# A change to a kernel

A Trainium2 kernel in Tile. Each change is traced through the code before it is run; then its result is given, and at the end why.

## The inputs

From the reference program:

~~~python
D_MODEL = 2048
BATCH = 1
SEQ = 256
DEPTH = 2
N_A_LAYERS = DEPTH // 2
N_B_LAYERS = DEPTH - N_A_LAYERS
EPS = 1e-6
GLA_HEADS = 4
GLA_KEY_DIM = D_MODEL // 2
GLA_VAL_DIM = D_MODEL
GLA_HEAD_K = GLA_KEY_DIM // GLA_HEADS
GLA_HEAD_V = GLA_VAL_DIM // GLA_HEADS
GLA_GATE_RANK = 16
GLA_GATE_NORMALIZER = 16.0
GLA_CHUNK = 64
MOBA_HEADS = 16
MOBA_HEAD_DIM = D_MODEL // MOBA_HEADS
MOBA_BLOCK = 256
MOBA_TOPK = 3
MOBA_Q_CHUNK = 32
REL_BUCKETS = 32
REL_MAX_DISTANCE = 128
FFN_HIDDEN = ((8 * D_MODEL // 3 + 255) // 256) * 256
CONV_WIDTH = 3
kernel_name = "yoco_gla_moba_convffn_t5bias"
_drawn_inputs = setup_inputs
def setup_inputs(seed: int = 0) -> dict:
    key = jax.random.key(seed)
    ks = jax.random.split(key, 21)
    f32 = jnp.float32
    def nrm(k, shape, scale):
        return jax.random.normal(k, shape, f32) * scale
    def gain(k, shape):
        return 1.0 + 0.02 * jax.random.normal(k, shape, f32)
    D, KD, VD, R = D_MODEL, GLA_KEY_DIM, GLA_VAL_DIM, GLA_GATE_RANK
    HD = MOBA_HEADS * MOBA_HEAD_DIM
    F = FFN_HIDDEN
    return {
        "x": nrm(ks[0], (BATCH, SEQ, D), 1.0),
        "gla_norm": gain(ks[1], (N_A_LAYERS, D)),
        "gla_w_in": nrm(ks[2], (N_A_LAYERS, D, 2 * KD + 2 * VD), D ** -0.5),
        "gla_gk_w1": nrm(ks[3], (N_A_LAYERS, D, R), D ** -0.5),
        "gla_gk_w2": nrm(ks[4], (N_A_LAYERS, R, KD), R ** -0.5),
        "gla_gk_b": nrm(ks[5], (N_A_LAYERS, KD), 0.1),
        "gla_o_norm": gain(ks[6], (N_A_LAYERS, GLA_HEAD_V)),
        "gla_w_out": nrm(ks[7], (N_A_LAYERS, VD, D), VD ** -0.5),
        "kv_norm": gain(ks[8], (D,)),
        "kv_w": nrm(ks[9], (D, 2 * HD), D ** -0.5),
        "k_norm_w": gain(ks[10], (MOBA_HEAD_DIM,)),
        "moba_norm": gain(ks[11], (N_B_LAYERS, D)),
        "moba_w_q": nrm(ks[12], (N_B_LAYERS, D, HD), D ** -0.5),
        "moba_q_norm": gain(ks[13], (N_B_LAYERS, MOBA_HEAD_DIM)),
        "moba_w_out": nrm(ks[14], (N_B_LAYERS, HD, D), HD ** -0.5),
        "rel_bias": nrm(ks[15], (REL_BUCKETS, MOBA_HEADS), 0.2),
        "ffn_norm": gain(ks[16], (DEPTH, D)),
        "ffn_w_up": nrm(ks[17], (DEPTH, D, 2 * F), D ** -0.5),
        "ffn_conv_w": nrm(ks[18], (DEPTH, CONV_WIDTH, 2 * F), CONV_WIDTH ** -0.5),
        "ffn_conv_b": nrm(ks[19], (DEPTH, 2 * F), 0.02),
        "ffn_w_down": nrm(ks[20], (DEPTH, F, D), F ** -0.5),
    }
def setup_inputs(seed=0):
    import zlib
    import numpy as np
    out = dict(_drawn_inputs(seed))
    spreads = {}
    factors = {'gla_o_norm': 4.389,
     'kv_norm': 8.0,
     'k_norm_w': 8.0,
     'moba_norm': 8.0,
     'moba_q_norm': 8.0,
     'ffn_norm': 3.051,
     'ffn_conv_b': 3.02,
     'rel_bias': 3.101}
    for name, (base, spread) in spreads.items():
        noise = np.random.default_rng([zlib.crc32(name.encode()), seed]).standard_normal(out[name].shape)
        drawn = base * np.exp(spread * noise) if base else spread * noise
        out[name] = __import__('jax').numpy.asarray(drawn.astype(out[name].dtype))
    for name, factor in factors.items():
        out[name] = (out[name] * factor).astype(out[name].dtype)
    return out
~~~

## The kernel

This version passes the check below. Parts that the changes do not touch are left out, as marked.

~~~python
import math
from contextlib import ExitStack
import concourse.bass as bass
import concourse.tile as tile
from concourse import mybir
from concourse._compat import with_exitstack
F32 = mybir.dt.float32
F32R = mybir.dt.float32r
I32 = mybir.dt.int32
AF = mybir.ActivationFunctionType
OP = mybir.AluOpType
AX = mybir.AxisListType
PSUM = bass.MemoryType.PSUM
DRAM = bass.MemoryType.DRAM
D = 2048
S = 256
KT = D // 128
NP = KT // 2
# ... lines 19 to 23 left out
F = 5632
FT = F // 128
EPS = 1e-6
NEG = -3.0e38
C_GN, C_KVN, C_MN, C_FN, C_ON, C_KN, C_QN, C_CW = 0, 16, 32, 48, 80, 84, 85, 86
C_CB = C_CW + 2 * 3 * 2 * FT
NC_COLS = C_CB + 2 * 2 * FT
# ... lines 31 to 40 stand in the diff
        self.nc, self.raw, self.parts = nc, raw, parts
        self.chunks, self.halves = [], []
        self.tiles, self.split = {}, {}
        self.n_dma = self.n_split = 0
        self.cuts, self.lead = {}, {}
        self.sums, self.slot = {}, None
    def add(self, w, g, cols):
        for c0 in range(0, cols, 2048):
            n = min(2048, cols - c0)
            for o in range(0, n, 1024):
                self.halves.append((len(self.chunks), o, "plain"))
            self.chunks.append((w, g, c0, n))
    def add_quads(self, w, g, order):
        for i, (_, seven) in enumerate(order):
            c = len(self.chunks)
            self.halves += ([(c, 0, "b11"), (c, 1024, "wide"), (c, 0, "t13"), (c, 0, "t24")] if seven else
                            [(c, 0, "wide"), (c, 1024, "wide")])
            self.chunks.append((w, g, 2048 * i, 2048))
    def _dma(self, upto):
        while self.n_dma < min(upto, len(self.chunks)):
            w, g, c0, n = self.chunks[self.n_dma]
            t = self.raw.tile([128, 2048], F32, name="wraw")
            for a, b in self.cuts.get(self.n_dma, ((0, n),)):
                rows = w[g, 128 * c0:128 * (c0 + n)].rearrange("(p c) -> p c", p=128)
                self.nc.sync.dma_start(t[:, a:b], rows[:, a:b])
# ... lines 66 to 69 left out
    def _sums(self, c):
        V, src = self.nc.vector, self.tiles[c]
# ... lines 72 to 75 left out
        self.sums[c] = {"t13": t13, "t24": t24}
    def prefetch(self, i):
        nc = self.nc
        while self.n_split < len(self.halves):
# ... lines 80 to 84 left out
            for c_, _, kind_ in self.halves[n:n + 3]:
                if kind_ == "b11" and c_ not in self.sums:
                    self._dma(c_ + 1)
                    self._sums(c_)
            src = self.sums[c][kind] if kind in ("t13", "t24") else self.tiles[c][:, o:o + 1024]
            if kind == "b11":
                src = src[:, :512]
# ... lines 92 to 96 left out
            for a, b in ((0, 512), (512, 1024)) if n == 0 else ((0, src.shape[1]),):
                nc.scalar.copy(hi[:, a:b], src[:, a:b])
                nc.vector.tensor_sub(lo[:, a:b], src[:, a:b], hi[:, a:b].bitcast(F32))
            self.split[n] = (hi, lo)
            self.n_split += 1
            if kind == "t24":
                del self.sums[c]
            if kind == "wide" and o == 1024 or kind == "plain" and (
                    self.n_split == len(self.halves) or self.halves[self.n_split][0] != c):
                del self.tiles[c]
                self._dma(c + 4)
    def get(self, i):
# ... lines 109 to 115 stand in the diff
    keep = ctx.enter_context(tc.tile_pool(name="keep", bufs=1))
    big = ctx.enter_context(tc.tile_pool(name="big", bufs=34))
    raw = ctx.enter_context(tc.tile_pool(name="raw", bufs=3))
    parts = ctx.enter_context(tc.tile_pool(name="parts", bufs=3))
    tmp = ctx.enter_context(tc.tile_pool(name="tmp", bufs=6))
    small = ctx.enter_context(tc.tile_pool(name="small", bufs=2))
    acc_ps = ctx.enter_context(tc.tile_pool(name="acc_ps", bufs=3, space=PSUM))
    mis_ps = ctx.enter_context(tc.tile_pool(name="mis_ps", bufs=2, space=PSUM))
    dram = ctx.enter_context(tc.tile_pool(name="dram", bufs=1, space=DRAM))
    def slot(shape, dt, name):
        return big.tile(shape, dt, name=name, tag="slot")
    def temp(name, shape=(128, 2, S), dt=F32):
# ... lines 128 to 155 stand in the diff
    def load_x(p):
        for i in range(2) if p == 0 else (slice(0, 2),):
            nc.sync.dma_start(h[p][:, i], xT[p].rearrange("a (b c) -> a b c", b=2)[:, i])
    ws.cuts = {0: ((0, 512), (512, 1024), (1024, 1536), (1536, 2048)), 1: ((0, 1024), (1024, 2048))}
    for p, at in ((0, (0, 0)), (1, (0, 512)), (2, (0, 1024)), (3, (1, 0)), (4, (1, 1024)), (5, (2, 0)), (6, (2, 0)),
                  (7, (3, 0))):
        ws.lead.setdefault(at, []).append(lambda p=p: load_x(p))
    w1f = slot([128, KT, 16], F32, "w1f")
    w2s = slot([17, KD], F32, "w2s")
    def load_rest():
        nc.sync.dma_start(w1f.rearrange("a b c -> a (b c)"), w1p)
# ... lines 167 to 193 stand in the diff
        y = temp("rs_y", shape)
        A.activation(y, m, AF.Ln)
        A.activation(y, y, AF.Exp, scale=-0.5)
        u = temp("rs_u", shape)
        A.activation(u, y, AF.Square)
        V.tensor_mul(u, u, m)
        V.tensor_scalar(u, u, -0.5, 1.5, op0=OP.mult, op1=OP.add)
        V.tensor_mul(dst, y, u)
    def spread_sum(ps, sq):
        halves_ = temp("sum_parts", dt=F32R)
# ... lines 204 to 219 stand in the diff
        later.append((cur[0] + steps, job))
    def step():
        due = [job for at, job in later if at <= cur[0]]
        later[:] = [(at, job) for at, job in later if at > cur[0]]
        for job in due:
            job()
        halves_ = ws.get(cur[0])
        cur[0] += 1
        return halves_
    def gemm(xs, kts):
        ps = acc_ps.tile([128, 2, 512], F32, name="acc")
        for q0 in range(0, kts, 4):
            hi, lo = step()
            order = [(k, b) for k in range(4) for b in range(2)]
            for k, b in sorted(order, key=lambda kb: kb[1]) if q0 == kts - 4 else order:
                kt = q0 + k
                x = xs(kt)
                c = k * 256 + b * 128
                T.matmul(ps[:, b, :], hi[:, c:c + 128], x, start=kt == 0, stop=False)
                T.matmul(ps[:, b, :S], lo[:, c:c + 128], x[:, :S], start=False, stop=kt == kts - 1)
        ws.prefetch(cur[0])
        return ps
    def gemm_tok(xs):
        ps = acc_ps.tile([128, 2, 512], F32, name="acc")
        for q0 in range(0, KT, 2):
            hi, lo = step()
            for k in range(2):
                kt = q0 + k
                x = xs(kt)
                wh, wl = hi[:, k * 512:(k + 1) * 512], lo[:, k * 512:(k + 1) * 512]
                for t in range(2):
                    xh, xl = x[:, 128 * t:128 * t + 128], x[:, S + 128 * t:S + 128 * t + 128]
                    T.matmul(ps[:, t, :], xh, wh, start=kt == 0, stop=False)
                    T.matmul(ps[:, t, :], xh, wl, start=False, stop=False)
                    T.matmul(ps[:, t, :], xl, wh, start=False, stop=kt == KT - 1)
        ws.prefetch(cur[0])
        return ps
    def rows(xs):
        return lambda kt: xs[kt // 2][:, kt % 2, :]
    def both(ps, name):
        t = temp(name)
        A.copy(t, ps[:, :, S:])
        V.tensor_add(t, t, ps[:, :, :S])
# ... lines 263 to 299 stand in the diff
        A.activation(v[1], ps[:, 1, :], AF.Copy, scale=r1)
    def mix(out_, v, n, ph, pl, p1):
        vh, vl = v[0][:, 0, n:n + 128], v[0][:, 1, n:n + 128]
        T.matmul(out_, vh, ph, start=True, stop=False)
        T.matmul(out_, vh, pl, start=False, stop=False)
        T.matmul(out_, vl, ph, start=False, stop=False)
        T.matmul(out_[:, 128:], v[1][:, n:n + 128], p1, start=False, stop=True)
# ... lines 307 to 320 left out
    def gate_rank():
        zps = bank("z", (128, 512))
        for kt in range(KT):
            T.matmul(zps, w1s[kt // 8][:, kt % 8, :], xs(kt), start=kt == 0, stop=kt == KT - 1)
# ... lines 325 to 361 left out
        ps = gemm_tok(xs)
        after((10, 3, 0, 0)[hd], lambda hd=hd, ps=ps: v_out(vg[hd], ps, nrm))
# ... lines 364 to 368 left out
    for hd in range(GH):
        ps = gemm(xs, KT)
        rstd = nrm.rstd
# ... lines 372 to 380 left out
        A.activation(eb, b, AF.Exp, scale=-1.0)
# ... lines 382 to 397 left out
    def gla_scores(hd):
        ke, qk = kie[hd], qq[hd]
        sp = bank("sT", (128, 384))
        jobs = [(0, 64, lambda a: ke[:, a, 0, 0, :], 0), (64, 128, lambda a: ke[:, a, 0, 1, :], 64),
                (128, 256, lambda a: qk[:, a, 384:512], 256),
                (256, 320, lambda a: ke[:, a, 1, 0, :], 128), (320, 384, lambda a: ke[:, a, 1, 1, :], 192)]
        for c0, c1, lhs, q0 in jobs:
            for a in range(2):
                T.matmul(sp[:, c0:c1], lhs(a), qk[:, a, q0:q0 + c1 - c0], start=a == 0, stop=a == 1)
        at = att[:, hd % 2, :]
        for c0 in (0, 256):
# ... lines 409 to 411 left out
    def gla_values(hd):
        at, v = att[:, hd % 2, :], vg[hd]
        o = slot([128, 4, S], F32, "o")
        sq = slot([128, 4, S], F32, "osq")
        for c in range(2):
            op = bank("oT", (128, 2, S))
            for i in range(2):
                n = (2 * c + i) * 128
                mix(op[:, i, :], v, n, attr[:, hd % 2, 0], attr[:, hd % 2, 1], at[:, 256:384])
            A.copy(o[:, 2 * c:2 * c + 2, :], op)
            A.activation(sq[:, 2 * c:2 * c + 2, :], op, AF.Square)
        V.tensor_add(sq[:, 0:2, :], sq[:, 0:2, :], sq[:, 2:4, :])
        V.tensor_add(sq[:, 0, :], sq[:, 0, :], sq[:, 1, :])
        heads[hd]["o"], heads[hd]["sq"] = o, sq
    def gla_norm(hd):
        sq = heads[hd].pop("sq")
        rp = bank("sum_o", (128, S))
        spread_sum(rp, sq[:, 0, :])
        r = rstd_o[:, hd, :]
        rsqrt(r, rp, 1.0 / HV, (128, S))
        heads[hd]["r"] = r
    for hd in range(GH):
        ps = gemm(xs, KT)
        q = both(ps, "q")
        V.scalar_tensor_tensor(q, q, 1.0 / 16.0, bc(rstd), op0=OP.mult, op1=OP.mult)
        eb = temp("eb")
        A.activation(eb, bcum[hd], AF.Exp)
        qk = qq[hd]
        V.tensor_mul(qk[:, :, :S], q, eb)
        A.copy(qk[:, :, 256:320], qk[:, :, 128:192])
# ... lines 442 to 448 stand in the diff
            g = both(ps, "g")
            V.tensor_mul(g, g, bc(rstd))
            A.activation(g, g, AF.Silu)
            V.tensor_mul(g, g, bc(heads[hd]["r"]))
            for i in range(2):
                V.scalar_tensor_tensor(g[:, i, :], heads[hd]["o"][:, 2 * c + i, :], col(C_ON + 2 * c + i),
# ... lines 455 to 487 stand in the diff
        for j in range(FT):
            ps = gemm(xs, KT)
            t = both(ps, "up")
            V.tensor_mul(t, t, bc(nrm.rstd))
            au = temp("au")
            for i in range(2):
                n = i * FT + j
                A.activation(au[:, i, :], t[:, i, :], AF.Identity, bias=col(cb + n),
                             scale=col(cw + 2 * 2 * FT + n))
                V.scalar_tensor_tensor(au[:, i, 1:], t[:, i, :S - 1], col(cw + 2 * FT + n), au[:, i, 1:],
                                       op0=OP.mult, op1=OP.add)
                V.scalar_tensor_tensor(au[:, i, 2:], t[:, i, :S - 2], col(cw + n), au[:, i, 2:],
                                       op0=OP.mult, op1=OP.add)
            A.activation(au[:, 0, :], au[:, 0, :], AF.Silu)
            V.tensor_mul(au[:, 0, :], au[:, 0, :], au[:, 1, :])
            if j % 2 == 0:
                hid.append(slot([128, 2, 2 * S], F32R, "hid"))
# ... lines 505 to 522 stand in the diff
            for k, seven in order:
                for n in ((1, 5, 7, 6, 4, 3, 2) if seven else (2, 3, 4, 8, 2, 3, 4, 8)):
                    left[n] += 3
            begun = set()
            def prod(n, x, w, f):
                hi, lo = (t[:, 512 * f:512 * f + 512] for t in w)
                if n not in p:
                    two = acc_ps.tile([128, 2, 512], F32, name="acc")
                    p.update({n: two[:, 0], {1: 6, 5: 7}[n]: two[:, 1]})
                for xp, wp in ((x[0], hi), (x[0], lo), (x[1], hi)):
                    left[n] -= 1
# ... lines 534 to 540 stand in the diff
            last = max(i for i, (k, seven) in enumerate(order) if seven)
            for i, (k, seven) in enumerate(order):
                for job in todo.get(i, ()):
                    job()
                if seven:
                    prod(1, part(k, 0, 0), step(), 0)
                    w = step()
                    prod(3, comb(k, 3), w, 0)
                    prod(2, part(k, 1, 0), w, 1)
                    w = step()
                    prod(5, comb(k, 0), w, 0)
                    prod(7, comb(k, 2), w, 1)
                    w = step()
                    prod(6, comb(k, 1), w, 0)
                    prod(4, part(k, 1, 1), w, 1)
# ... lines 556 to 657 stand in the diff
        oh = slot([32, 384], F32, "oh")
        rl = small.tile([32, MH], F32, name="rl", bufs=1)
        nc.gpsimd.dma_start(oh, onehot)
        nc.gpsimd.dma_start(rl, rel)
        bp = bank("biasrow", (MH, 384))
        T.matmul(bp, rl, oh, start=True, stop=True)
        brow = temp("brow", (MH, 384))
        A.copy(brow, bp)
        V.memset(brow[:, 0:127], NEG)
        bscr = dram.tile([MH, 384], F32, name="bscr")
        nc.gpsimd.dma_start(bscr, brow)
        for g in range(4):
            t = slot([128, 4, S], F32, "bias")
            s = bscr[:]
            nc.gpsimd.dma_start(t, bass.AP(tensor=s.tensor, offset=s.offset + 4 * g * 384,
                                           ap=[[1, 128], [384, 4], [1, S]]))
            bias.append(t)
# ... lines 675 to 681 stand in the diff
        V.tensor_reduce(ss, sq.rearrange("p t (h d) -> p (t h) d", d=128), axis=AX.X, op=OP.add)
        V.tensor_scalar(ss, ss, 1.0 / 128, EPS, op0=OP.mult, op1=OP.add)
        rr = small.tile([128, 8], F32, name="rr")
        nc.gpsimd.tensor_tensor(rr, ss, mhalf, op=OP.pow)
# ... lines 686 to 688 left out
    def features(t_, c, f, scale, c0):
        tp = bank("tr", (128, 2, S))
        for i in range(2):
            for t in range(2):
                T.transpose(tp[:, i, 128 * t:128 * t + 128],
                            t_[:, t, (2 * c + i) * 128:(2 * c + i + 1) * 128], ident)
        whole, halves_ = f[0][:, 2 * c:2 * c + 2, :], f[1][c]
        A.activation(whole, tp[:, :, :128], AF.Copy, scale=scale)
        hi, lo = halves_[:, :, 0, :], halves_[:, :, 1, :]
        A.activation(hi, tp[:, :, c0:], AF.Copy, scale=scale)
        V.scalar_tensor_tensor(lo, tp[:, :, c0:], scale, hi.bitcast(F32), op0=OP.mult, op1=OP.subtract)
    qf, kf, ox = [], [], []
    pts = [None] * MH
    p0s, p1s = [], []
    def softmax(hd):
        (q0, q1), (k0, k1) = qf[hd // 4], kf[hd // 4]
        q1, k1 = q1[hd // 2 % 2][:, hd % 2], k1[hd // 2 % 2][:, hd % 2]
        sp = bank("s", (128, 384))
        T.matmul(sp[:, 0:128], q0[:, hd % 4, :], k0[:, hd % 4, :], start=True, stop=True)
        for i, (a, b) in enumerate(((0, 0), (0, 1), (1, 0))):
            T.matmul(sp[:, 128:384], q1[:, a, :], k1[:, b, :], start=i == 0, stop=i == 2)
        s = temp("s", (128, 384))
        st = small.tile([128, 4], F32, name="st")
        bt = bias[hd // 4][:, hd % 4, :]
        for t, (c0, c1) in enumerate(((0, 128), (128, 384))):
            n = c1 - c0
            rev = bass.AP(tensor=bt.tensor, offset=bt.offset + n - 1, ap=[bt.ap[0], [-1, n]])
            V.tensor_tensor_reduce(s[:, c0:c1], sp[:, c0:c1], rev, -1.0, 3.0e38, OP.add, OP.min,
                                   st[:, t:t + 1])
            A.activation(s[:, c0:c1], s[:, c0:c1], AF.Exp, bias=st[:, t:t + 1], scale=-1.0,
                         accum_out=st[:, 2 + t:3 + t])
        V.reciprocal(st[:, 2:4], st[:, 2:4])
        for t, (c0, c1) in enumerate(((0, 128), (128, 384))):
            V.tensor_scalar(s[:, c0:c1], s[:, c0:c1], st[:, 2 + t:3 + t], None, op0=OP.mult)
        pts[hd] = s
    def turn(hd):
        s = pts[hd]
        tp = bank("pT", (128, 384))
        for c in range(3):
            T.transpose(tp[:, 128 * c:128 * c + 128], s[:, 128 * c:128 * c + 128], ident)
        if hd % 8 == 0:
            p1s.append(slot([128, 8, 128], F32, "p1"))
        if hd % 2 == 0:
# ... lines 732 to 739 stand in the diff
            mix(op[:, i, :], v, (hd % 4) * 128, p0[:, 0], p0[:, 1], p1s[hd // 8][:, hd % 8])
        o = slot([128, 2, 2 * S], F32R, "ox")
        split(o[:, :, :S], o[:, :, S:], op)
# ... lines 743 to 750 stand in the diff
        t_ = head_norm(ps, "q")
        if g % 2 == 0:
            q8 = slot([128, 8, 128], F32, "q0")
        q1 = slot([128, 4, 2, 128], F32R, "q1")
        f = (q8[:, g % 2 * 4:g % 2 * 4 + 4], (q1[:, 0:2], q1[:, 2:4]))
        qf.append(f)
        for c in range(2):
            after(3 + c, lambda t_=t_, c=c, f=f: features(t_, c, f, 1.0, 128))
    xs = rows(xkv)
    for g in range(4):
        ps = gemm_tok(xs)
# ... lines 762 to 765 left out
        kf.append(f)
        for c in range(2):
            after(3 + c, lambda t_=t_, c=c, f=f: features(t_, c, f, kqw, 0))
        for i in range(4):
            after(5 + i, lambda i=i, g=g: softmax(4 * g + i))
            after(7 + i, lambda i=i, g=g: turn(4 * g + i))
    for g in range(4):
        ps = gemm_tok(xs)
        if g % 2 == 0:
            vm1 = slot([128, 2, 512], F32, "vm1")
        v = (slot([128, 2, 512], F32R, "vm0"), vm1[:, g % 2, :])
        v_out(v, ps, n_q)
# ... lines 778 to 787 stand in the diff
    g, _, n = w.shape
    full = n // 2048 * 2048
    body = w[:, :, :full].reshape(g, 128, full // 2048, 2048).transpose(0, 2, 1, 3).reshape(g, -1)
    return np.ascontiguousarray(np.concatenate([body, w[:, :, full:].reshape(g, -1)], axis=1))
def _groups(w, width):
    k, n = w.shape
    return _chunks(w.reshape(k // 128, 128, n // width, width).transpose(2, 1, 0, 3)
                   .reshape(n // width, 128, -1))
def _quads(w, orders):
    import numpy as np
    k, n = w.shape
    q = w.reshape(k // 256, 2, 128, n // 1024, 2, 512).transpose(3, 2, 0, 1, 4, 5)
    q = np.stack([q[..., 0, 0, :], q[..., 0, 1, :], q[..., 1, 1, :], q[..., 1, 0, :]], axis=3)
    q = np.stack([q[g][:, [k for k, _ in order]] for g, order in enumerate(orders)])
    return _chunks(q.reshape(n // 1024, 128, -1))
def _pairs(w):
    k, n = w.shape
    j = n // 256
    return _chunks(w.reshape(k // 128, 128, 2, j, 128).transpose(3, 1, 0, 2, 4).reshape(j, 128, -1))
def _buckets():
    import numpy as np
    d = np.arange(256)
    big = 16 + (np.log(np.maximum(d, 1).astype(np.float32) / np.float32(16))
                / np.float32(math.log(8.0)) * np.float32(16)).astype(np.int32)
    b = np.where(d < 16, d, np.minimum(big, 31))
    oh = np.zeros((32, 384), np.float32)
    oh[b, 127 + d] = 1.0
    return oh
def kernel(**inputs):
    import numpy as np
    import concourse.bacc as bacc
    from concourse.bass_utils import run_bass_kernel_spmd
    a = {k: np.asarray(v) for k, v in inputs.items()}
    def cols(v):
        return np.ascontiguousarray(v.reshape(-1, 128).T)
    def slab(t):
        return np.ascontiguousarray(t.reshape(NP, 2, 128, S).transpose(0, 2, 1, 3)).reshape(NP, 128, 2 * S)
    cst = np.concatenate(
        [cols(a["gla_norm"][0]), cols(a["kv_norm"]), cols(a["moba_norm"][0]), cols(a["ffn_norm"][0]),
         cols(a["ffn_norm"][1]), cols(a["gla_o_norm"][0]), cols(a["k_norm_w"]), cols(a["moba_q_norm"][0])]
        + [cols(a["ffn_conv_w"][l]) for l in range(2)] + [cols(a["ffn_conv_b"][l]) for l in range(2)], axis=1)
    win = a["gla_w_in"][0]
    i = np.arange(128)
    msk = np.concatenate([np.eye(128, dtype=np.float32),
# ... lines 832 to 837 stand in the diff
        "w2a": np.ascontiguousarray(np.concatenate([a["gla_gk_w2"][0], a["gla_gk_b"]], axis=0)),
        "w_k": _groups(win[:, KD:2 * KD], 256),
# ... lines 840 to 854 stand in the diff
    nc = bacc.Bacc("TRN2", target_bir_lowering=False, num_devices=1)
    args = [nc.dram_tensor(n, v.shape, mybir.dt.from_np(v.dtype), kind="ExternalInput").ap()
            for n, v in arrays.items()]
    args.append(nc.dram_tensor("out_0_dram", (2, 128, D), F32, kind="ExternalOutput").ap())
    with tile.TileContext(nc, schedule_with_timeline_sim=True) as tc:
        trunk(tc, *args)
    r = run_bass_kernel_spmd(nc, [arrays], core_ids=[0])
    y = np.asarray(r.results[0]["out_0_dram"])
    return np.ascontiguousarray(y.reshape(1, S, D))
~~~

## The check

Each version is built for the chip and then run in the instruction-level simulator with its race detector on. The run must end, and the outputs must be finite and agree with the reference within bounds. A version can fail by a data race, a semaphore race, a deadlock, NaN or inf, wrong values, a read of memory that it has not written, or a refusal by the build. The simulator fills memory that was never written with NaN and refuses most reads of bytes that still belong to an earlier tile. Tile gives a tile its slot at its first write; tiles of one tag take their slots in the order in which the code first writes them, while other ready work may be reordered; a deadlock over slots is found when the kernel is built. The race detector takes semaphore waits and drains, with what follows from them, as order. Queue order serves between TensorE's matmuls and transposes, except in the row-tile case below; on another engine it does not order a compute instruction's write after an earlier compute instruction's read, whatever the distance. It also counts as data races, when nothing orders them, two engines on one PSUM bank and 32-partition quadrant, reads included; two matmuls from different row tiles of one tiling mode into one bank and quadrant; and two Pool instructions in which different Q7 cores both read or both write the same 16 partitions, the cores being counted from each operand's start partition. A wait on an engine's compute instruction covers its earlier compute instructions. Most reads of SBUF or PSUM bytes last written under another tensor's name are refused, padding included.

## Change 1, to the kernel above

~~~diff
--- before.py
+++ after.py
@@ -31,10 +31,14 @@
 def _order(text):
     return [(int(k.rstrip("+")), k.endswith("+")) for k in text.split()]
 EARLY = (1, 3, 5, 7)
-ORDERS = [[_order("0 2 4 1+ 6 3+ 8 5+ 10 7+ 12 16 9+ 14 11+ 17 13+ 18 15+ 19 20 21"),
-           _order("0 2 4 6 8 10 1+ 12 3+ 14 5+ 16 7+ 17 9+ 18 11+ 19 13+ 20 15+ 21")],
-          [_order("0 2 4 1+ 6 3+ 8 5+ 10 7+ 12 16 9+ 14 11+ 17 13+ 18 15+ 19 20 21"),
-           _order("0 1+ 2 3+ 4 5+ 6 7+ 8 16 9+ 10 11+ 12 17 13+ 14 15+ 18 19 20 21")]]
+ORDERS = {
+    "go": [_order("0 1+ 2 3+ 4 5+ 6 7"), _order("0 2 4 1+ 6 3+ 5 7")],
+    "dn0": [_order("0 2 4 1+ 6 3+ 8 5+ 10 7+ 12 16 9+ 14 11+ 17 13+ 18 15+ 19 20 21"),
+            _order("0 2 4 6 8 1+ 10 3+ 12 5+ 14 7+ 16 9+ 17 11+ 18 13+ 19 15+ 20 21")],
+    "mo": [_order("0 2 4 1+ 5 3+ 6 7"), _order("0 2 4 1+ 6 3+ 5 7")],
+    "dn1": [_order("0 2 4 1+ 6 3+ 8 5+ 10 7+ 12 16 9+ 14 11+ 17 13+ 18 15+ 19 20 21"),
+            _order("0 1+ 2 3+ 4 5+ 6 7+ 8 16 9+ 10 11+ 12 17 13+ 14 15+ 18 19 20 21")],
+}
 class WeightStream:
     AHEAD = 2
     def __init__(self, nc, raw, parts):
@@ -109,7 +113,7 @@
         self.prefetch(i)
         return self.split.pop(i)
 @with_exitstack
-def trunk(ctx: ExitStack, tc: tile.TileContext, xT, cst, msk, w1p, w2a, w_k, w_qa, w_v, w_g, w_go,
+def trunk(ctx: ExitStack, tc: tile.TileContext, xT, x_tok, cst, msk, w1p, w2a, w_k, w_qa, w_v, w_g, w_go,
           w_up0, w_dn0, w_kk, w_kv, w_mq, w_mo, w_up1, w_dn1, rel, onehot, out):
     nc = tc.nc
     V, A, T = nc.vector, nc.scalar, nc.tensor
@@ -128,28 +132,30 @@
         return tmp.tile(list(shape), dt, name=name, tag="temp")
     def bank(name, shape):
         return mis_ps.tile(list(shape), F32, name=name, tag="bank")
+    def acc_pair():
+        two = acc_ps.tile([128, 2, 512], F32, name="acc")
+        return [two[:, i].rearrange("p (a b) -> p a b", a=2) for i in range(2)]
     ws = WeightStream(nc, raw, parts)
-    plan = [(w_v, 4, 8192), (w_k, 4, 4096), (w_qa, 4, 4096), (w_g, 8, 4096), (w_go, 8, 4096),
-            (w_up0, FT, 4096), (w_dn0, 2, None),
-            (w_mq, 4, 8192), (w_kk, 4, 8192), (w_kv, 4, 8192), (w_mo, 8, 4096),
-            (w_up1, FT, 4096), (w_dn1, 2, None)]
+    plan = [(w_v, 4, 8192), (w_k, 4, 4096), (w_qa, 4, 4096), (w_g, 8, 4096), (w_go, "go", None),
+            (w_up0, FT, 4096), (w_dn0, "dn0", None),
+            (w_mq, 4, 8192), (w_kk, 4, 8192), (w_kv, 4, 8192), (w_mo, "mo", None),
+            (w_up1, FT, 4096), (w_dn1, "dn1", None)]
     for w, groups, cols in plan:
+        if cols is None:
+            for g, order in enumerate(ORDERS[groups]):
+                ws.add_quads(w, g, order)
+            continue
         for g in range(groups):
-            if cols:
-                ws.add(w, g, cols)
-            else:
-                ws.add_quads(w, g, ORDERS[int(w is w_dn1)][g])
+            ws.add(w, g, cols)
     ws.slot = slot
     hs = [slot([128, 2, 2, S], F32, f"h{p}") for p in range(NP // 2)]
     h = [hs[p // 2][:, p % 2] for p in range(NP)]
     cs = keep.tile([128, NC_COLS], F32, name="cs")
     mk = keep.tile([128, 256], F32, name="mk")
     ones = keep.tile([128, 128], F32R, name="ones")
-    one = keep.tile([128, 1], F32, name="one")
     kqw = keep.tile([128, 1], F32, name="kqw")
     mhalf = keep.tile([128, 8], F32, name="mhalf")
     V.memset(ones.bitcast(F32), 1.0)
-    V.memset(one, 1.0)
     A.preload_act_table_set("natural_log_exp_and_others")
     V.memset(mhalf, -0.5)
     A.dma_start(cs[:, :C_CW], cst[:, :C_CW])
@@ -167,27 +173,24 @@
         nc.sync.dma_start(w2s, w2a)
         nc.sync.dma_start(cs[:, C_CW:], cst[:, C_CW:])
         nc.sync.dma_start(mk, msk)
+        for c in range(4):
+            xt.append(slot([128, 2, 512], F32, "xt"))
+            nc.sync.dma_start(xt[c], x_tok[:, :, 512 * c:512 * c + 512].rearrange("t p f -> p t f"))
+    xt = []
     ws.lead[5, 0] = [load_rest]
     ws._dma(3)
     ident = mk[:, 0:128]
     tri = mk[:, 128:256].bitcast(I32)
     def col(c):
         return cs[:, c:c + 1]
-    def make_xw(p, c, name):
+    def make_xw(p, c, name, src):
         x = slot([128, 2, 2 * S], F32R, name)
         for i in range(2):
             n = col(c + 2 * p + i)
-            A.activation(x[:, i, :S], h[p][:, i, :], AF.Copy, scale=n)
-            V.scalar_tensor_tensor(x[:, i, S:], h[p][:, i, :], n, x[:, i, :S].bitcast(F32),
+            A.activation(x[:, i, :S], src[:, i, :], AF.Copy, scale=n)
+            V.scalar_tensor_tensor(x[:, i, S:], src[:, i, :], n, x[:, i, :S].bitcast(F32),
                                    op0=OP.mult, op1=OP.subtract)
         return x
-    def add_squares(p, acc):
-        if p == 0:
-            A.activation(acc, h[p], AF.Square)
-        else:
-            sq = temp("hsq")
-            A.activation(sq, h[p], AF.Square)
-            V.tensor_add(acc, acc, sq)
     def rsqrt(dst, src, scale, shape):
         m = temp("rs_m", shape)
         V.tensor_scalar(m, src, scale, EPS, op0=OP.mult, op1=OP.add)
@@ -204,16 +207,6 @@
         split(halves_[:, 0], halves_[:, 1], sq)
         for i in range(2):
             T.matmul(ps, ones, halves_[:, i], start=i == 0, stop=i == 1)
-    def token_rstd(acc, columns):
-        ps = bank("sum_h", (128, S + 2))
-        V.tensor_add(acc[:, 0], acc[:, 0], acc[:, 1])
-        spread_sum(ps[:, :S], acc[:, 0])
-        for t in range(2 if columns else 0):
-            T.matmul(ps[:, S + t:S + t + 1], acc[:, 0, 128 * t:128 * t + 128], one, start=True, stop=True)
-        n = S + 2 if columns else S
-        r = small.tile([128, S + 2], F32, name="rstd_h")
-        rsqrt(r[:, :n], ps[:, :n], 1.0 / D, (128, n))
-        return r
     cur = [0]
     later = []
     def after(steps, job):
@@ -263,37 +256,47 @@
         return t
     def bc(r):
         return r[:, None, :S].to_broadcast([128, 2, S])
-    def residual(ps, p):
-        V.tensor_add(h[p], h[p], ps[:, :, S:])
-        V.tensor_add(h[p], h[p], ps[:, :, :S])
     def split(dst_hi, dst_lo, src):
         A.copy(dst_hi, src)
         V.tensor_sub(dst_lo, src, dst_hi.bitcast(F32))
     class Norm:
-        def __init__(self, c, name, columns=False):
-            self.c, self.name, self.columns, self.xs = c, name, columns, []
-            self.acc = keep.tile([128, 2, S], F32, name="acc_sq", tag="acc_sq")
-        def operand(self, p):
-            self.xs.append(make_xw(p, self.c, self.name))
-        def feed(self, p):
-            self.operand(p)
-            add_squares(p, self.acc)
+        def __init__(self, c, name, along=False):
+            self.c, self.name, self.along, self.xs = c, name, along, []
+            self.ss = small.tile([128, 2, 4], F32, name="ss_n")
+        def operand(self, p, src):
+            self.xs.append(make_xw(p, self.c, self.name, src))
+        def square(self, t, c, src):
+            A.activation(temp("junk", (128, 512)), src, AF.Square, accum_out=self.ss[:, t, c:c + 1])
         def close(self):
-            self.rstd = token_rstd(self.acc, self.columns)
-    nrm = Norm(C_GN, "xw", True)
+            m = small.tile([128, 2], F32, name="m_n")
+            self.col = small.tile([128, 2], F32, name="col_n")
+            V.tensor_reduce(m, self.ss, axis=AX.X, op=OP.add)
+            V.tensor_scalar(m, m, 1.0 / D, EPS, op0=OP.mult, op1=OP.add)
+            nc.gpsimd.tensor_tensor(self.col, m, mhalf[:, :2], op=OP.pow)
+        def spread(self):
+            d = temp("diag", (128, 2, 128))
+            for t in range(2):
+                V.tensor_scalar(d[:, t], ident, self.col[:, t:t + 1], None, op0=OP.mult)
+            ps = bank("row", (128, S))
+            spread_sum(ps, d.rearrange("p a b -> p (a b)"))
+            self.rstd = small.tile([128, S], F32, name="rstd_h")
+            A.copy(self.rstd, ps)
+    nrm = Norm(C_GN, "xw")
     for p in range(2):
-        nrm.operand(p)
+        nrm.operand(p, h[p])
     for p in range(2, NP):
-        after(p - 1, lambda p=p: nrm.operand(p))
-    for p in range(NP):
-        after(8 + p, lambda p=p: add_squares(p, nrm.acc))
-    after(17, nrm.close)
+        after(p - 1, lambda p=p: nrm.operand(p, h[p]))
+    for c in range(4):
+        for t in range(2):
+            after(8 + 2 * c + t, lambda c=c, t=t: nrm.square(t, c, xt[c][:, t]))
+    after(16, nrm.close)
+    after(17, nrm.spread)
     xs = rows(nrm.xs)
     vg0 = [slot([128, 2, 512], F32R, f"vg0{hd}") for hd in range(GH)]
     vg1 = [slot([128, 2, 512], F32, f"vg1{i}") for i in range(2)]
     vg = [(vg0[hd], vg1[hd // 2][:, hd % 2, :]) for hd in range(GH)]
     def v_out(v, ps, n):
-        r0, r1 = (n.rstd[:, S + t:S + t + 1] for t in range(2))
+        r0, r1 = (n.col[:, t:t + 1] for t in range(2))
         A.activation(v[0][:, 0, :], ps[:, 0, :], AF.Copy, scale=r0)
         V.scalar_tensor_tensor(v[0][:, 1, :], ps[:, 0, :], r0, v[0][:, 0, :].bitcast(F32),
                                op0=OP.mult, op1=OP.subtract)
@@ -442,7 +445,23 @@
         V.tensor_mul(qk[:, :, 320:384], qk[:, :, 192:256], dec[hd][:, :, 2:3].to_broadcast([128, 2, 64]))
         for lag, job in ((2, gla_scores), (4, gla_values), (6, gla_norm)):
             after(lag, lambda job=job, hd=hd: job(hd))
-    go = []
+    def combine(k, halves_, into):
+        (a0, a1), (b0, b1) = halves_
+        t = temp("comb", (128, 4, 128))
+        V.tensor_add(t[:, 0], a1, b1)
+        V.tensor_sub(t[:, 1], t[:, 0], a0)
+        V.tensor_sub(t[:, 2], a0, a1)
+        V.tensor_sub(t[:, 3], b0, t[:, 1])
+        c = slot([128, 4, 2, 128], F32R, "comb")
+        split(c[:, :, 0], c[:, :, 1], t)
+        into[k] = c
+    def combine_parts(k, xs, into):
+        t = temp("whole")
+        V.tensor_add(t, xs[k][:, :, :S], xs[k][:, :, S:])
+        combine(k, [(t[:, i, :128], t[:, i, 128:]) for i in range(2)], into)
+    def sevens(name):
+        return {k for order in ORDERS[name] for k, seven in order if seven}
+    go, go_sums = [], {}
     for hd in range(GH):
         for c in range(2):
             ps = gemm(xs, KT)
@@ -455,33 +474,12 @@
                                        g[:, i, :], op0=OP.mult, op1=OP.mult)
             gx = slot([128, 2, 2 * S], F32R, "go")
             split(gx[:, :, :S], gx[:, :, S:], g)
+            if len(go) in sevens("go"):
+                combine(len(go), [(g[:, i, :128], g[:, i, 128:]) for i in range(2)], go_sums)
             go.append(gx)
-    def project(xs, kts, norms):
-        for p in range(NP):
-            ps = gemm(xs, kts)
-            residual(ps, p)
-            for n in norms:
-                n.feed(p)
-        for n in norms:
-            after(2, n.close)
-    def combine(k, halves_):
-        (a0, a1), (b0, b1) = halves_
-        t = temp("comb", (128, 4, 128))
-        V.tensor_add(t[:, 0], a1, b1)
-        V.tensor_sub(t[:, 1], t[:, 0], a0)
-        V.tensor_sub(t[:, 2], a0, a1)
-        V.tensor_sub(t[:, 3], b0, t[:, 1])
-        c = slot([128, 4, 2, 128], F32R, "comb")
-        split(c[:, :, 0], c[:, :, 1], t)
-        combos[k] = c
-    combos = {}
-    def combine_parts(k, hid):
-        t = temp("whole")
-        V.tensor_add(t, hid[k][:, :, :S], hid[k][:, :, S:])
-        combine(k, [(t[:, i, :128], t[:, i, 128:]) for i in range(2)])
     def ffn(layer, nrm, then):
         xs = rows(nrm.xs)
-        hid = []
+        hid, sums = [], {}
         whole = [None, None]
         cw = C_CW + layer * 3 * 2 * FT
         cb = C_CB + layer * 2 * FT
@@ -505,18 +503,15 @@
             split(hid[-1][:, j % 2, :S], hid[-1][:, j % 2, S:], au[:, 0, :])
             whole[j % 2] = (au[:, 0, :128], au[:, 0, 128:])
             if j % 2 and j // 2 in EARLY:
-                combine(j // 2, whole)
-        then(hid)
-    def down(layer, hid, ready, jobs):
-        def late(k):
-            return lambda: combine_parts(k, hid)
-        done = set(EARLY)
-        for b, order in enumerate(ORDERS[layer]):
-            new = [k for k, seven in order if seven and k not in done]
-            done |= set(new)
-            todo = dict(jobs.get(b, {}))
+                combine(j // 2, whole, sums)
+        then(hid, sums)
+    def down(name, xs, combos, res, done, jobs):
+        for b, order in enumerate(ORDERS[name]):
+            new = [k for k, seven in order if seven and k not in combos]
+            todo = dict(jobs if b else {})
             for i, k in enumerate(new):
-                todo.setdefault(2 + 2 * i, []).append(late(k))
+                todo.setdefault(2 * i if name == "mo" else 2 + 2 * i, []).append(
+                    lambda k=k: combine_parts(k, xs, combos))
             low = acc_ps.tile([128, 2, 512], F32, name="acc")
             p = {2: low[:, 0], 3: low[:, 1], 4: bank("p4", (128, 512)), 8: bank("p8", (128, 512))}
             left = dict.fromkeys(range(1, 9), 0)
@@ -534,7 +529,7 @@
                     T.matmul(p[n], xp, wp, start=n not in begun, stop=left[n] == 0)
                     begun.add(n)
             def part(k, i, t):
-                x = hid[k][:, i, 128 * t:]
+                x = xs[k][:, i, 128 * t:]
                 return x[:, :128], x[:, S:S + 128]
             def comb(k, f):
                 return combos[k][:, f, 0], combos[k][:, f, 1]
@@ -556,102 +551,73 @@
                 else:
                     for a in range(2):
                         w = step()
-                        for n, t, f in ((2, 0, a), (3, 0, 1 - a), (4, 1, a), (8, 1, 1 - a)):
+                        for n, t, f in ((2, 0, a), (4, 1, a), (3, 0, 1 - a), (8, 1, 1 - a)):
                             prod(n, part(k, a, t), w, f)
                 if i == last:
-                    sums = ready(b, p)
+                    r = [temp(f"c{n}", (128, 512)) for n in range(4)]
+                    A.copy(r[0], p[1])
+                    V.tensor_add(r[1], r[0], p[6])
+                    V.tensor_add(r[2], r[1], p[7])
+                    V.tensor_add(r[1], r[1], p[5])
+                    V.tensor_add(r[3], r[2], p[5])
+                    for n in range(4):
+                        nc.gpsimd.dma_start(r[n], res(n // 2, 2 * b + n % 2), accum_op=OP.add)
             ws.prefetch(cur[0])
-            sums(b, p)
-    def u_sums(p, r):
-        u3 = temp("u3", (128, 512))
-        if r is None:
-            r = [temp(f"c{i}", (128, 512)) for i in (0, 1)] + [u3, temp("c3", (128, 512))]
-            A.copy(r[0], p[1])
-            V.tensor_add(r[1], r[0], p[6])
-            V.tensor_add(u3, r[1], p[7])
-            V.tensor_add(r[1], r[1], p[5])
-            V.tensor_add(r[3], u3, p[5])
-            return r
-        u2 = temp("u2", (128, 512))
-        A.copy(u2, p[1])
-        V.tensor_add(r[0], r[0], p[1])
-        V.tensor_add(u2, u2, p[6])
-        V.tensor_add(u3, u2, p[7])
-        V.tensor_add(u2, u2, p[5])
-        V.tensor_add(r[1], r[1], u2)
-        V.tensor_add(r[2], r[2], u3)
-        V.tensor_add(r[3], r[3], u3)
-        V.tensor_add(r[3], r[3], p[5])
-        return r
-    hscr = dram.tile([2, 128, D], F32, name="hscr")
-    def turn_h(c, t):
-        tp = bank("hT", (128, 512))
-        for i in range(4):
-            T.transpose(tp[:, 128 * i:128 * i + 128], h[2 * c + i // 2][:, i % 2, 128 * t:128 * t + 128], ident)
-        x = temp("hT", (128, 512))
-        A.copy(x, tp)
-        nc.gpsimd.dma_start(hscr[t, :, 512 * c:512 * c + 512], x)
-    def last_down(hid):
-        def ready(b, p):
-            r = []
-            for t in range(2):
-                for c in range(2):
-                    x = temp("res", (128, 512))
-                    nc.gpsimd.dma_start(x, hscr[t, :, 1024 * b + 512 * c:1024 * b + 512 * c + 512])
-                    r.append(x)
-            u_sums(p, r)
-            def end(b, p):
-                for x, n, t, c in zip(r, (2, 3, 4, 8), (0, 0, 1, 1), (0, 1, 0, 1)):
-                    V.tensor_add(x, x, p[n])
-                    c0 = 1024 * b + 512 * c
-                    (A if n == 8 else nc.sync).dma_start(out[t, :, c0:c0 + 512], x)
-            return end
-        down(1, hid, ready, {})
-    hspill = dram.tile([NP, 128, 2 * S], F32, name="hspill")
-    def park(p):
-        nc.gpsimd.dma_start(hspill[p], h[p].rearrange("a b c -> a (b c)"))
-    def first_down(hid, nrm):
-        blocks = {}
-        def ready(b, p):
-            blocks[b] = r = u_sums(p, None)
-            def end(b, p):
-                for x, n in zip(r, (2, 3, 4, 8)):
-                    V.tensor_add(x, x, p[n])
-            return end
+            for n, i in ((0, 2), (2, 4), (1, 3), (3, 8)):
+                V.tensor_add(r[n], r[n], p[i])
+                done(n // 2, 2 * b + n % 2, r[n])
+    def scratch(name):
+        t = dram.tile([2, 128, D], F32, name=name)
+        return lambda a, c: t[a, :, 512 * c:512 * c + 512]
+    def onward(nrm, keep_row, parked=None):
+        sums = {}
+        def done(t, c, x):
+            sums[t, c] = x
+            nc.gpsimd.dma_start(keep_row(t, c), x)
+            nrm.square(t, c, x)
         def back(q, where):
-            r = blocks[q // 4]
             tp = where()
-            c, i0 = q % 4 // 2, q % 2 * 2
             for i in range(2):
                 for t in range(2):
-                    T.transpose(tp[:, i, 128 * t:128 * t + 128],
-                                r[2 * t + c][:, 128 * (i0 + i):128 * (i0 + i) + 128], ident)
-            V.tensor_add(h[q], h[q], tp)
-            nrm.feed(q)
-        def load_back(m):
-            hs[m] = slot([128, 2, 2, S], F32, "h")
-            for q in (2 * m, 2 * m + 1):
-                h[q] = hs[m][:, q % 2]
-                nc.gpsimd.dma_start(h[q], hspill[q].rearrange("a (b c) -> a b c", b=2))
+                    f = 128 * (q % 2 * 2 + i)
+                    T.transpose(tp[:, i, 128 * t:128 * t + 128], sums[t, q // 2][:, f:f + 128], ident)
+            nrm.operand(q, tp)
+            if parked is not None:
+                x = temp("hf")
+                A.copy(x, tp)
+                nc.gpsimd.dma_start(parked[q], x.rearrange("a b c -> a (b c)"))
         pair = []
         def in_acc():
             if not pair:
-                two = acc_ps.tile([128, 2, 512], F32, name="acc")
-                pair.extend(two[:, i].rearrange("p (a b) -> p a b", a=2) for i in range(2))
+                pair.extend(acc_pair())
             return pair.pop(0)
-        jobs = {3 + q: [lambda q=q: back(q, in_acc)] for q in range(4)}
-        for m, i in enumerate((1, 2, 15, 16)):
-            jobs.setdefault(i, []).append(lambda m=m: load_back(m))
-        down(0, hid, ready, {1: jobs})
+        def in_bank():
+            return bank("hf", (128, 2, S))
+        return done, back, in_acc, in_bank
+    def middle(name, xs, combos, res, nrm, keep_row, at, feature_major, parked=None):
+        done, back, in_acc, in_bank = onward(nrm, keep_row, parked)
+        jobs = {}
+        for q, i in enumerate(at):
+            jobs.setdefault(i, []).append(lambda q=q: back(q, in_acc))
+        down(name, xs, combos, res, done, jobs)
         for q in range(4, NP):
-            after(1 + (q - 4) // 2, lambda q=q: back(q, lambda: bank("hf", (128, 2, S))))
-        after(5, nrm.close)
+            after(1 if feature_major else 1 + (q - 4) // 2,
+                  lambda q=q: back(q, in_acc if feature_major and q < 6 else in_bank))
+        after(2, nrm.close)
+        if feature_major:
+            after(3, nrm.spread)
+    rows1, rows2, rows3 = scratch("rows1"), scratch("rows2"), scratch("rows3")
+    hspill = dram.tile([NP, 128, 2 * S], F32, name="hspill")
+    def from_input(t, c):
+        return x_tok[t, :, 512 * c:512 * c + 512]
+    def last_down(hid, sums):
+        def done(t, c, x):
+            (A if t and c % 2 else nc.sync).dma_start(out[t, :, 512 * c:512 * c + 512], x)
+        down("dn1", hid, sums, rows3, done, {})
     n_ffn = Norm(C_FN, "xw")
-    project(rows(go), KT, [n_ffn])
-    for p in range(NP):
-        after(6 + 2 * p, lambda p=p: park(p))
-    n_q = Norm(C_MN, "xw", True)
-    ffn(0, n_ffn, lambda hid: first_down(hid, n_q))
+    middle("go", go, go_sums, from_input, n_ffn, rows1, (1, 1, 2, 2), True)
+    n_q = Norm(C_MN, "xw")
+    ffn(0, n_ffn, lambda hid, sums: middle("dn0", hid, sums, rows1, n_q, rows2, (2, 2, 3, 4), False, hspill))
     V.scalar_tensor_tensor(kqw, col(C_KN), 128.0 ** -0.5, col(C_QN), op0=OP.mult, op1=OP.mult)
     bias = []
     def bias_rows():
@@ -675,7 +641,7 @@
     def head_norm(ps, name):
         t_, sq = slot([128, 2, 512], F32, name), slot([128, 2, 512], F32, "hsq")
         for t in range(2):
-            r = n_q.rstd[:, S + t:S + t + 1]
+            r = n_q.col[:, t:t + 1]
             A.activation(sq[:, t, :], ps[:, t, :], AF.Square, scale=r)
             A.activation(t_[:, t, :], ps[:, t, :], AF.Copy, scale=r)
         ss = small.tile([128, 8], F32, name="ss")
@@ -732,8 +698,13 @@
             p0s.append(slot([128, 2, 2, S], F32R, "p0"))
         split(p0s[-1][:, hd % 2, 0], p0s[-1][:, hd % 2, 1], tp[:, :256])
         A.copy(p1s[-1][:, hd % 8], tp[:, 256:])
+    lent = []
     def values(v, p):
-        op = bank("o", (128, 2, S))
+        if p < 6:
+            op = bank("o", (128, 2, S))
+        else:
+            lent[:] = lent or acc_pair()
+            op = lent.pop(0)
         for i in range(2):
             hd = 2 * p + i
             p0 = p0s[p][:, i]
@@ -743,8 +714,15 @@
         ox.append(o)
     xkv = []
     after(1, bias_rows)
+    hf = []
+    def fetch(m):
+        hf.append(slot([128, 2, 2, S], F32, "hf"))
+        for q in (0, 1):
+            nc.gpsimd.dma_start(hf[m][:, q], hspill[2 * m + q].rearrange("a (b c) -> a b c", b=2))
+    for m in range(NP // 2):
+        after(18 + m, lambda m=m: fetch(m))
     for p in range(NP):
-        after(26 + p, lambda p=p: xkv.append(make_xw(p, C_KVN, "xkv")))
+        after(26 + p, lambda p=p: xkv.append(make_xw(p, C_KVN, "xkv", hf[p // 2][:, p % 2])))
     xs = rows(n_q.xs)
     for g in range(4):
         ps = gemm_tok(xs)
@@ -778,10 +756,7 @@
         for c in range(2):
             after(1 + c, lambda v=v, p=2 * g + c: values(v, p))
     n_ffn = Norm(C_FN + KT, "xw")
-    project(rows(ox), KT, [n_ffn])
-    for c in range(4):
-        for t in range(2):
-            after(6 + 2 * (2 * c + t), lambda c=c, t=t: turn_h(c, t))
+    middle("mo", ox, {}, rows2, n_ffn, rows3, (1, 1, 2, 2), True)
     ffn(1, n_ffn, last_down)
 def _chunks(w):
     import numpy as np
@@ -832,6 +807,7 @@
                           (i[None, :] >= i[:, None]).astype(np.float32)], axis=1)
     arrays = {
         "xT": slab(np.ascontiguousarray(a["x"][0].T)),
+        "x_tok": np.ascontiguousarray(a["x"][0].reshape(2, 128, D)),
         "cst": np.ascontiguousarray(cst),
         "msk": np.ascontiguousarray(msk),
         "w1p": np.ascontiguousarray(a["gla_gk_w1"][0].reshape(KT, 128, 16).transpose(1, 0, 2)).reshape(128, -1),
@@ -840,15 +816,15 @@
         "w_qa": _groups(win[:, :KD], 256),
         "w_v": _groups(win[:, 2 * KD:2 * KD + VD], 512),
         "w_g": _groups(win[:, 2 * KD + VD:], 256),
-        "w_go": _groups(a["gla_w_out"][0], 256),
+        "w_go": _quads(a["gla_w_out"][0], ORDERS["go"]),
         "w_up0": _pairs(a["ffn_w_up"][0]),
-        "w_dn0": _quads(a["ffn_w_down"][0], ORDERS[0]),
+        "w_dn0": _quads(a["ffn_w_down"][0], ORDERS["dn0"]),
         "w_kk": _groups(a["kv_w"][:, :D], 512),
         "w_kv": _groups(a["kv_w"][:, D:], 512),
         "w_mq": _groups(a["moba_w_q"][0], 512),
-        "w_mo": _groups(a["moba_w_out"][0], 256),
+        "w_mo": _quads(a["moba_w_out"][0], ORDERS["mo"]),
         "w_up1": _pairs(a["ffn_w_up"][1]),
-        "w_dn1": _quads(a["ffn_w_down"][1], ORDERS[1]),
+        "w_dn1": _quads(a["ffn_w_down"][1], ORDERS["dn1"]),
         "rel": np.ascontiguousarray(a["rel_bias"]),
         "onehot": _buckets(),
     }
~~~

### Trace

1. Hunks, in order.
- ORDERS becomes a dict with new "go" and "mo" lists and a changed dn0[1].
- `trunk` gains `x_tok`. `acc_pair` takes one `acc` tile (two banks). The plan sends w_go and w_mo through `add_quads`. `one` goes.
- `load_rest` loads four `xt` slots. `make_xw` takes `src`. `add_squares`, `token_rstd` and `residual` go.
- `Norm` now uses `ss_n`, `m_n`, `col_n` (small), `junk` and `diag` (temp) and bank `row`.
- `combine` takes `into`. The g loop makes combos 1, 3 and 5.
- `down` is general: r in four temps, an accumulating gpsimd DMA, then p2/p4/p3/p8 added. The plain product order changes.
- `onward`/`middle` replace `project`, `park`, `load_back` and `turn_h`. DRAM tiles are rows1, rows2, rows3 and hspill.
- `values` for p 6 and 7 borrows an acc pair. `fetch` fills `hf`. The host adds `x_tok` and new quad layouts.

2. Orders and weights. "go"[0] holds 0,1,2,3,4,5,6,7 once each; go[1], mo[0] and mo[1] likewise; dn0[1] lists 22 values, 0 to 21. `_quads` on 2048x2048 gives 8 row pairs and 2 column groups, matching two orders. Each plain chunk has two halves against two `step()` calls, and each seven has four against four. Halves are [W00,W01] then [W11,W10]. For a=1, f=1 is W10, going to p2 and p4, and f=0 is W11, going to p3 and p8. The reordered tuple keeps these pairings, and `left` counts 6 per plain chunk for each. Correct.

3. Arguments. `arrays` has xT, x_tok, cst, and `trunk` takes the same sequence. `x_tok` is (2,128,2048); "t p f -> p t f" gives [128,2,512], the xt shape. `xt = []` runs before `ws._dma(3)`, and lead (5,0) fires when chunk 5 is loaded, through `_dma(c + 4)` after chunk 1 is split, near step 3. Squares start at step 8, so xt exists.

4. Norm. Are all of `ss` written before the reduce? For the first norm, 8+2c+t covers steps 8 to 15, eight columns; close is at 16 and spread at 17. The first `v_out` is at 8+10=18 and needs `col`. The second is at 19. In later norms `done` runs for (t,c) over both blocks, before close at +2. [128,2,4] reduces to [128,2]; pow on Pool has SBUF operands only. `spread` builds diag(col), and ones.T times it gives the token row on all partitions. The up gemm takes 4 steps and spread fires at offset 3, before `nrm.rstd` is read. Closed.

5. Sums. r0=p1, r1=p1+p6, r2=r1+p7, r1+=p5, r3=r2+p5; then r0+=p2, r2+=p4, r1+=p3, r3+=p8. These are the old sums. n//2 is the token half and 2b+n%2 the column block, as in `res`. The DMA casts nothing and comes from gpsimd; the Trainium skill's DMA page puts accumulation on that path. It also warns that nothing holds the bytes between its read and write. Here r[n] is a tracked tile, DVE's earlier accesses come before it, and the next touch, `V.tensor_add(r[n], r[n], p[i])`, must wait for it. x_tok is never written; rows1 to rows3 are dram tiles, each written by `done` in a prior stage. With bufs=1, do they share a tag through the variable `t`? The acc tiles are called `ps`, `low` and `two` yet must share six banks, so the tag follows `name`. They are distinct.

6. Banks in `down`. p4 and p8 hold both mis banks; low, 1/6 and 5/7 hold all three acc slots. In go block 1 the first seven is at i=3. Jobs at i=1 take one pair and at i=2 a second, both read before `prod(1` writes. Live: low plus one pair, at most 2. mo[1] also has its first seven at 3. dn0[1] has it at 5, with jobs at 2,2,3,4. Could a pending job ask for a mis bank? The last k-phase `turn` is due 10 steps on, inside 32 v steps; gla_norm is due at 6, inside 32 g steps. `values` 6 and 7 fall in steps 1 and 2 of mo block 0, and `if p < 6:` moves them to an acc pair. Its second bank is popped at step 2, before index 3. After the block, q 4 and 5 take a pair beside the gemm's acc, 2 of 3; q 6 and 7 take banks freed by the final adds. No slot cycle.

7. Reads of `tp`. ScalarE and VectorE both read one bank in `make_xw`, with i=1 on ScalarE possibly meeting i=0 on VectorE. Tile serializes two engines on one bank within a tensor. The STT has a single PSUM input. Both sources are [128,2,256] views. Legal.

8. Feature order. q//2 picks the 512 block and 128*(q%2*2+i) the column. xs entries append in q order. Feature-major backs run at offset 1, while xs[4] is read at step 2. Token gemms need xs[4] at step 4, with backs at 1 and 2.

9. Temps, six. r takes 4 and junk rotates in the other two. In dn0 block 1, four r plus one hf is 5, and there are no new combos. mo's combine_parts at i 0 and 2 belong to block 0, before its r, needing 2. Late-phase brow and diag come after releases begin. Enough.

10. Slots, 34. The up phase: 8 xw + 22 hid + 4 combos = 34. Nothing new stays live: `h` is gone and the go slots are freed. dn0 block 0: 22+8, two weight sums and two split weight tiles (`whi`, `wlo`) = 34. Block 1 at i=2: 20+8+2=30 without weight tiles; at i=4: 18+8+4=30, plus 2 sums and 2 split weight tiles is 34. The g phase trades four h slots for three combos. Early, xt replaces h after step 6; before that 4+2+4+8=18 plus the gate weights. The q phase holds hf (4) only from step 18, where h stood all along. The exact left-out slots of the GLA phase cannot be counted, but the total there is not larger.

11. ox. mo block 0 needs ox[6] at i=6; it is appended at step 1. ox[1] and ox[3] exist for jobs 0 and 2, used at 3 and 5. go combos are keyed by `len(go)` before the append: 1, 3, 5, from the same `g`.

12. hspill. All eight are parked by offset 2, fetched at 18 to 21 and used from 26; hf[p//2][:, p%2] matches. SBUF shrinks: acc_sq (2048 bytes) leaves and the small tiles are tiny.

13. Precision. The seven-product scheme on w_go and w_mo keeps hi/lo three-term products. With one MoBA block for 256 tokens, no top-k choice can flip.

14. Weighing. No fault is found. The riskiest access is the accumulating DMA into r[n], closed by the tracked in-place add that follows; next is the 34-slot peak, which is unchanged. A pass is forecast.

Verdict before the run: it passes the check (chance of passing: 77 in 100).

### Result

The version passed the check. It also gave the right result on a Trainium2 chip.

## Why change 1 passed

A near version deadlocked:

~~~text
DeadlockException: Deadlock detected!
Tile o_12191 (needed by I-12192, InstMatmult from kernel.py::303) is waiting for a slot of tag 'bank' of pool 'mis_ps' (bufs=2); all of that tag's slots are held by p4_12167, p8_12168.
Tile wraw_12240 (needed by I-12241, InstDMACopy from kernel.py::69) is waiting for a slot of tag 'wraw' (without tag= or offset=, a tile's tag is its name) of pool 'raw' (bufs=3); all of that tag's slots are held by wraw_12103, wraw_12125, wraw_12159.
If the tiles on a line above must be live at the same time, raise bufs= for their tag or give some of them another tag.
  line 828, in kernel: with tile.TileContext(nc, schedule_with_timeline_sim=True) as tc:
~~~

From that version to this one:

~~~diff
--- before.py
+++ after.py
@@ -133,4 +133,7 @@
     def bank(name, shape):
         return mis_ps.tile(list(shape), F32, name=name, tag="bank")
+    def acc_pair():
+        two = acc_ps.tile([128, 2, 512], F32, name="acc")
+        return [two[:, i].rearrange("p (a b) -> p a b", a=2) for i in range(2)]
     ws = WeightStream(nc, raw, parts)
     plan = [(w_v, 4, 8192), (w_k, 4, 4096), (w_qa, 4, 4096), (w_g, 8, 4096), (w_go, "go", None),
@@ -587,6 +590,5 @@
         def in_acc():
             if not pair:
-                two = acc_ps.tile([128, 2, 512], F32, name="acc")
-                pair.extend(two[:, i].rearrange("p (a b) -> p a b", a=2) for i in range(2))
+                pair.extend(acc_pair())
             return pair.pop(0)
         def in_bank():
@@ -697,6 +699,11 @@
         split(p0s[-1][:, hd % 2, 0], p0s[-1][:, hd % 2, 1], tp[:, :256])
         A.copy(p1s[-1][:, hd % 8], tp[:, 256:])
+    lent = []
     def values(v, p):
-        op = bank("o", (128, 2, S))
+        if p < 6:
+            op = bank("o", (128, 2, S))
+        else:
+            lent[:] = lent or acc_pair()
+            op = lent.pop(0)
         for i in range(2):
             hd = 2 * p + i
~~~

The tightest place is the start of `middle("mo", ox, {}, rows2, ...)`. `values` for p 6 and 7 is queued by `after(1 + c, ...)` behind the last v gemm, so it runs in steps 1 and 2 of mo block 0. By then `p4` and `p8`, both from `bank(...)`, are first written in step 0 and hold both `mis_ps` slots until the block's final adds. Those adds need products of `xs[6]` and `xs[7]`, which are `ox[6]` and `ox[7]`, and `values` makes these.

The near version asked for `bank("o", ...)` there. Its message names that wait: `o_12191` wants tag 'bank', held by `p4_12167` and `p8_12168`. The `wraw` line is likely a consequence, since weights cannot be released behind the stalled products.

Here `if p < 6:` keeps the bank only for the earlier pairs. The last two take the halves of one `acc_pair()`. At that point `low` holds one of three acc slots and the lent tile a second. Both halves are written and split by step 2. The first seven-product chunk of that order, `1+`, is at index 3 and then needs two more acc slots, so the lent one is free in time. The slot rule comes from the code's `bufs` counts and the message.

The trace in hindsight. The forecast was right. Step 6 decided it: it found the pending `values` jobs, the two held banks and the `if p < 6:` line, which is exactly the near version's fault.

Step 3 has a false statement. Step 2 of the hunks' checking is sound, but step 3 says chunk 5 is loaded "through `_dma(c + 4)` after chunk 1 is split". `_dma(5)` stops at chunk 4; chunk 5 needs `_dma(6)`, after chunk 2 is split. The conclusion, xt before step 8, still stands.

The firing of `ws.lead` and the weight sums in slots rest on left-out lines, as does the GLA-phase total that step 10 could not form. The pass settles that the slots suffice, that the accumulating DMA into `r[n]` is ordered, and that the values are within bounds.

To carry over. When a phase is changed so that it holds every slot of a PSUM tag across a whole block, list the jobs deferred from the previous phase that fire inside it, and check that none asks for that tag while the block waits for its result.
